# A change to a kernel

A Trainium2 kernel in Tile. Each change is traced through the code before it is run; then its result is given, and at the end why.

## The inputs

From the reference program:

~~~python
D_MODEL = 1024
BATCH = 1
SEQ = 128
DEPTH = 2
DEC_BATCH = 1
DEC_SEQ = 512
PAST_LEN = 128
GRID_W = 64
ROPE_BASE = 10000.0
EPS = 1e-6
Q_BLOCK = 128
H_A = 4
DK_A = 64
DV_A = 128
GATE_RANK = 16
GATE_TAU = 16.0
CHUNK = 64
W_A = H_A * DV_A
H_B = 8
Q_RANK = 384
KV_RANK = 256
NOPE_B = 64
ROPE_B = 32
V_B = 64
QK_B = NOPE_B + ROPE_B
W_B = H_B * V_B
H_C = 4
D_C = 64
W_C = H_C * 2 * D_C
D_FF = 4 * D_MODEL
N_BRANCH = 3
IN_WIDTHS = (H_A * DK_A, H_A * DK_A, W_A, W_A, 2 * GATE_RANK, Q_RANK, KV_RANK, ROPE_B, H_C * 2 * D_C, H_C * 2 * D_C, W_C, N_BRANCH * D_MODEL)
IN_COLS = sum(IN_WIDTHS)
kernel_name = 'hybrid_gla_mla_diff_prefix_dit_step'
~~~

The reference program's inputs, by name, type and shape:

~~~text
x_prompt: float32 [1, 128, 1024]
x_sample: float32 [1, 512, 1024]
state_gla: float32 [1, 2, 2, 4, 64, 128]
cache_mla_ckv: float32 [1, 2, 128, 256]
cache_mla_krope: float32 [1, 2, 128, 32]
cache_diff_k: float32 [1, 2, 128, 4, 2, 64]
cache_diff_v: float32 [1, 2, 128, 4, 128]
c: float32 [1, 1024]
c_ctx: float32 [1024]
w_mod: float32 [2, 1024, 6144]
b_mod: float32 [2, 6144]
g_norm1: float32 [2, 1024]
g_norm2: float32 [2, 1024]
w_in: float32 [2, 1024, 6848]
w_gla_a2: float32 [2, 2, 16, 256]
b_gla_a: float32 [2, 2, 256]
g_gla_out: float32 [2, 128]
g_mla_qa: float32 [2, 384]
g_mla_kva: float32 [2, 256]
w_mla_uq: float32 [2, 384, 768]
w_mla_uk: float32 [2, 256, 512]
w_mla_uv: float32 [2, 256, 512]
g_mla_q: float32 [2, 96]
g_mla_k: float32 [2, 96]
g_diff_q: float32 [2, 64]
g_diff_k: float32 [2, 64]
lam_qk: float32 [2, 4, 64]
g_diff_sub: float32 [2, 128]
w_o_gla: float32 [2, 512, 1024]
w_o_mla: float32 [2, 512, 1024]
w_o_diff: float32 [2, 512, 1024]
w_out: float32 [2, 1024, 1024]
w_mlp1: float32 [2, 1024, 4096]
w_mlp2: float32 [2, 4096, 1024]
~~~

## The kernel

This version passes the check below. Parts that the changes do not touch are left out, as marked.

~~~python
import math
from contextlib import ExitStack, contextmanager
import numpy as np
import concourse.bacc as bacc
import concourse.bass as bass
import concourse.tile as tile
from concourse import mybir
from concourse.bass_utils import run_bass_kernel_spmd
F32 = mybir.dt.float32
F32R = mybir.dt.float32r
I32 = mybir.dt.int32
U8 = mybir.dt.uint8
AF = mybir.ActivationFunctionType
ALU = mybir.AluOpType
AX = mybir.AxisListType
PSUM = bass.MemoryType.PSUM
DRAM = bass.MemoryType.DRAM
D = 1024
DEPTH = 2
NL = 512
NP = 128
T = NL + NP
EPS = 1e-6
GRID_W = 64
HALVES = ((0, 256), (256, 640))
PARTS = (((0, 256, 0),), ((256, 512, 0), (512, 640, 1)))
LEVELS = (64, 32, 16, 8, 4, 2)
VEC = 32
TAGS = {
# ... lines 30 to 35 left out
    "ya": ("gla", 2), "yb": ("yb", 2), "yc": ("dif", 3), "pd0": ("dif", 4), "pd1": ("dif", 2), "gth": ("gth", 3),
    "qdn": ("lat", 5), "kvn": ("lat", 5), "junk": ("lat", 1), "ckvc": ("lat", 1), "latp": ("lat", 2),
    "latq": ("latT", 6), "latk": ("latT", 4),
    "gla_q": ("gla", 1), "gla_k": ("gla", 1), "gla_es": ("gla", 1), "gla_p": ("gla", 10), "gla_v": ("gla", 5),
    "wa2": ("gla", 1), "aT": ("gla", 2), "gla_t0": ("gla", 2), "gla_t1": ("gla", 2),
    "gla_t2": ("gla", 2), "gla_A": ("gla", 2), "gla_o": ("gla", 2),
    **{f"gla_z{h}": ("gla", 1) for h in LEVELS},
    "mla_sq": ("mla", 1), "mla_v": ("mla", 6), "mla_kn": ("mla", 6), "mla_qn": ("mla", 5),
    "mla_pp": ("mla", 1), "mla_qh": ("mla", 2), "mla_ql": ("mla", 2), "mla_kh": ("mla", 2), "mla_kl": ("mla", 2),
    "pt": ("att", 4), "mla_th": ("mla", 2), "mla_tl": ("mla", 2), "mla_tmp": ("mla", 1), "mla_tmp2": ("mla", 1),
    "rt1_32": ("tab", 1), "rt2_32": ("tab", 1), "rt1_64": ("dif", 1), "rt2_64": ("dif", 1),
    "tabdq": ("dif", 1), "tabdk": ("dif", 1), "df_q": ("dif", 5), "df_k": ("dfr", 5), "df_v": ("dif", 10),
    "df_sq": ("dif", 1), "df_qh": ("dif", 2), "df_ql": ("dif", 2), "df_kh": ("dif", 2), "df_kl": ("dif", 2),
    "df_kc": ("dif", 2), "df_vc": ("dif", 2), "df_at": ("dif", 3), "df_pp0": ("dif", 1), "df_pp1": ("dif", 1),
    "df_atp": ("dif", 2), "df_ysq": ("dif", 1), "df_yn": ("dif", 2),
    "yin": ("mrg", 2), "yh": ("mrg", 4), "yl": ("mrg", 4), "th": ("mrg", 2), "mh": ("mo", 8), "ml": ("mo", 8),
    "xin": ("xin", 2), "mjunk": ("mj", 1), "uh": ("mlp", 8), "ul": ("mlp", 8), "relu": ("mlp", 3),
}
PSB = {"pm": {"condb": 1, "g": 4}, "pgla": {"g": 2, "go": 4, "gt": 2}, "patt": {"g": 3, "sc": 2, "y": 1}}
ROW = 448
class Net:
    def __init__(self, nc, tc, a):
        self.nc, self.tc, self.a = nc, tc, a
    def S(self, shape, dt, name):
        pool, bufs = TAGS[name] if name in TAGS else ("small", 2)
        return self.pools[pool].tile(list(shape), dt, name=name, tag=name, bufs=bufs)
    def P(self, shape, name):
        if name == "t":
            name = "g"
        return self.ps.tile(list(shape), F32, name=name, tag=name, bufs=PSB[self.psn][name])
    def load_w(self, src, shape, eng=None):
        nc = self.nc
        raw = self.S(shape, F32, "wraw")
        nc.sync.dma_start(raw, src)
        hi = self.S(shape, F32R, "whi")
        lo = self.S(shape, F32R, "wlo")
        nc.scalar.copy(hi, raw)
        (eng or nc.vector).tensor_tensor(lo, raw, hi.bitcast(F32), op=ALU.subtract)
        return hi, lo
    def mm3(self, out, wh, wl, xh, xl, first, last):
        mm = self.nc.tensor.matmul
        mm(out, wh, xh, start=first, stop=False)
        mm(out, wh, xl, start=False, stop=False)
        mm(out, wl, xh, start=False, stop=last)
    def gemm(self, out, ws, hs, c0, c1):
        n = len(hs)
        for k in range(n):
            (wh, wl), (xh, xl) = ws[k], hs[k]
            self.mm3(out, wh, wl, xh[:, c0:c1], xl[:, c0:c1], k == 0, k == n - 1)
    def gemm_nat(self, out, ws, hs, t0):
        n = len(hs)
        for k in range(n):
            (wh, wl), (xh, xl) = ws[k], hs[k]
            self.mm3(out, xh[:, t0:t0 + 128], xl[:, t0:t0 + 128], wh, wl, k == 0, k == n - 1)
    def rsqrt(self, out, ss, inv_n, n):
        nc = self.nc
        v = self.S([128, n], F32, f"rq_v{n}")
        nc.vector.tensor_scalar(v, ss, inv_n, EPS, op0=ALU.mult, op1=ALU.add)
        t = self.S([128, n], F32, f"rq_t{n}")
        nc.vector.tensor_scalar(t.bitcast(I32), v.bitcast(I32), 1, None, op0=ALU.logical_shift_right)
        nc.vector.tensor_scalar(out.bitcast(I32), t.bitcast(I32), -1.0, float(0x5F3759DF), op0=ALU.mult, op1=ALU.add)
        for _ in range(3):
            nc.vector.tensor_tensor(t, out, out, op=ALU.mult)
            nc.vector.scalar_tensor_tensor(t, t, -0.5, v, op0=ALU.mult, op1=ALU.mult)
            nc.vector.scalar_tensor_tensor(out, t, 1.5, out, op0=ALU.add, op1=ALU.mult)
    def split(self, src, n_free, hi, lo):
        nc = self.nc
        nc.scalar.copy(hi, src)
        nc.vector.tensor_tensor(lo, src, hi.bitcast(F32), op=ALU.subtract)
    def fill(self, n):
        while n > 0 and self.fillq:
            if next(self.fillq[0], self) is self:
                self.fillq.pop(0)
            else:
                n -= 1
    @staticmethod
    def drain(g):
        for _ in g:
            pass
    def consts(self):
        nc, a = self.nc, self.a
        C = lambda shape, name, dt=F32: self.cst.tile(list(shape), dt, name=name)
        self.ident = C([128, 128], "ident")
        nc.sync.dma_start(self.ident, a["ident"])
        self.vec = C([128, DEPTH, VEC], "vec")
        nc.sync.dma_start(self.vec, a["vec"])
        self.bmod = C([128, DEPTH, 48], "bmod")
        nc.sync.dma_start(self.bmod, a["bmod"])
        self.one = C([128, 1], "one")
        nc.vector.memset(self.one, 1.0)
        self.modv = [C([128, 48, 2], f"modv{l}") for l in range(DEPTH)]
        self.moda = [C([128, 48, 2], f"moda{l}") for l in range(DEPTH)]
    def consts2(self):
        nc, a = self.nc, self.a
        C = lambda shape, name, dt=F32: self.cst.tile(list(shape), dt, name=name)
        self.tri = C([128, 128], "tri")
        nc.sync.dma_start(self.tri, a["tri"])
        self.mask = C([128, len(LEVELS), 128], "mask", U8)
        for i in range(len(LEVELS)):
            m = self.S([128, 128], F32, "maskf")
            nc.sync.dma_start(m, a["mask"][:, i])
            nc.vector.tensor_copy(self.mask[:, i], m)
        self.rope = C([128, 4, 192], "rope")
        nc.sync.dma_start(self.rope, a["rope"])
    def cond(self):
        nc = self.nc
        if self.csil is None:
            self.csil = self.cst.tile([128, 16], F32, name="csil")
            nc.sync.dma_start(self.csil, self.a["cond"])
            th = self.S([128, 16], F32, "cth")
            nc.scalar.activation(th, self.csil, AF.Tanh, scale=0.5)
            nc.vector.scalar_tensor_tensor(self.csil, th, 1.0, self.csil, op0=ALU.add, op1=ALU.mult)
            nc.vector.tensor_scalar(self.csil, self.csil, 0.5, None, op0=ALU.mult)
        cb = self.P([128, 16, 128], "condb")
        for j in range(16):
            nc.tensor.matmul(cb[:, j], self.csil[:, j:j + 1].to_broadcast([128, 128]), self.ident)
        self.condb = cb.rearrange("p (s j) n -> p s (j n)", s=2)
    def mod_tile(self, l, i):
        nc = self.nc
        w = self.S([128, 1024], F32, "wraw")
        nc.sync.dma_start(w, self.a["wmod"][l, i])
        for s in range(2):
            junk = self.S([128, 1024], F32, "mjunk")
            nc.vector.tensor_tensor_reduce(
                out=junk, in0=w, in1=self.condb[:, s], scale=1.0, scalar=0.0,
                op0=ALU.mult, op1=ALU.add, accum_out=self.modv[l][:, i, s:s + 1])
        if i % 8 == 7:
            self.mod_fin(l, i // 8)
    def mod_tile_pe(self, i):
        nc = self.nc
        w = self.S([128, 8, 128], F32, "wraw")
        nc.sync.dma_start(w, self.a["wmods"][i])
        p = self.P([128, 512], "g")
        for k in range(8):
            nc.tensor.matmul(p[:, 0:2], w[:, k], self.csil[:, k::8], start=(k == 0), stop=(k == 7))
        nc.scalar.copy(self.modv[0][:, 8 + i], p[:, 0:2])
        if i == 7:
            self.mod_fin(0, 1)
    def mod_fin(self, l, kind):
        nc = self.nc
        sl = slice(kind * 8, kind * 8 + 8)
        nc.vector.tensor_tensor(
            self.moda[l][:, sl], self.modv[l][:, sl],
            self.bmod[:, l, sl].unsqueeze(2).to_broadcast([128, 8, 2]), op=ALU.add)
        if kind in (1, 4):
            g0 = 0 if kind == 1 else 8
            nc.vector.scalar_tensor_tensor(
                self.moda[l][:, sl], self.moda[l][:, sl], 1.0,
                self.vec[:, l, g0:g0 + 8].unsqueeze(2).to_broadcast([128, 8, 2]), op0=ALU.add, op1=ALU.mult)
        if kind == 2:
            nc.vector.tensor_scalar(self.moda[l][:, sl], self.moda[l][:, sl], 0.5, None, op0=ALU.mult)
    def mod_some(self, n):
        for _ in range(n):
            if self.pending:
                self.mod_tile(*self.pending.pop(0))
    def stat_begin(self):
        self.sq = self.S([128, T], F32, "sqacc")
        self.sq_first = {0: True, 1: True}
    def stat_add(self, x, half):
        nc = self.nc
        c0, c1 = HALVES[half]
        if self.sq_first[half]:
            nc.scalar.activation(self.sq[:, c0:c1], x[:, c0:c1], AF.Square)
            self.sq_first[half] = False
            return
        t = self.S([128, 384], F32, "sqt")
        nc.scalar.activation(t[:, :c1 - c0], x[:, c0:c1], AF.Square)
        nc.vector.tensor_tensor(self.sq[:, c0:c1], self.sq[:, c0:c1], t[:, :c1 - c0], op=ALU.add)
    def norm(self, l, which, xs):
        nc = self.nc
        oa, ob = (8, 0) if which == 0 else (32, 24)
        hh = [self.S([128, T], F32R, "hh") for k in range(8)]
        hl = [self.S([128, T], F32R, "hl") for k in range(8)]
        for half, (c0, c1) in enumerate(HALVES):
# ... lines 210 to 218 left out
            for k in range(8):
# ... lines 220 to 227 left out
                nc.scalar.copy(hh[k][:, c0:c1], t[:, :n])
                (nc.gpsimd if k % 2 else nc.vector).tensor_tensor(
                    hl[k][:, c0:c1], t[:, :n], hh[k][:, c0:c1].bitcast(F32), op=ALU.subtract)
        return list(zip(hh, hl))
# ... lines 232 to 249 left out
    def rope_tables(self, which):
        nc = self.nc
        for nm, g0, n, o in which:
            cs = self.S([128, 4, 2, n], F32, f"tab{nm}")
            g = self.row[:, g0:g0 + n]
            nc.gpsimd.tensor_tensor(
                cs[:, :, 0], self.rope[:, :, o:o + n], g.unsqueeze(1).to_broadcast([128, 4, n]), op=ALU.mult)
            q = n // 4
            gs = g.rearrange("p (a b c) -> p a b c", a=2, b=2)
            for tt in range(4):
                sv = self.rope[:, tt, o + n:o + 2 * n].rearrange("p (a b c) -> p a b c", a=2, b=2)
                dv = cs[:, tt, 1].rearrange("p (a b c) -> p a b c", a=2, b=2)
                for b in range(2):
                    nc.gpsimd.tensor_tensor(dv[:, :, b], sv[:, :, b], gs[:, :, 1 - b], op=ALU.mult)
            self.tab[nm] = cs
    def rotate(self, out, x, tab, tt, grp, n, eng):
# ... lines 266 to 278 left out
    def proj_tail(self, l, h):
        nc = self.nc
        w = [self.load_w(self.a["wn2"][l, j], [128, 4, 192]) for j in range(2)]
        ws = [(w[k // 4][0][:, k % 4], w[k // 4][1][:, k % 4]) for k in range(8)]
        self.qdn = [self.S([128, 384], F32, "qdn") for t in range(5)]
        self.krn = self.S([128, 5, 32], F32, "krn")
        self.aan = self.S([128, 5, 33], F32, "aan")
        nc.vector.memset(self.aan[:, :, 32:33], 1.0)
        for tt in range(5):
            p = self.P([128, 512], "g")
            self.gemm_nat(p[:, :192], ws, h, tt * 128)
            nc.scalar.copy(self.qdn[tt][:, 256:384], p[:, 0:128])
            nc.vector.tensor_copy(self.krn[:, tt], p[:, 128:160])
            nc.vector.tensor_copy(self.aan[:, tt, 0:32], p[:, 160:192])
        nc.sync.dma_start(self.a["o_kr"][l], self.krn[:, 4])
    def proj_nat(self, l, idx, h, outs):
        nc = self.nc
        w = [self.load_w(self.a["wn"][l, idx, j], [128, 4, 256]) for j in range(2)]
        ws = [(w[k // 4][0][:, k % 4], w[k // 4][1][:, k % 4]) for k in range(8)]
        for tt in range(5):
            p = self.P([128, 512], "g")
            self.gemm_nat(p[:, :256], ws, h, tt * 128)
            nc.scalar.copy(outs[tt], p[:, :256])
            yield
# ... lines 303 to 336 left out
    def gla_r(self, l, h, js):
        nc = self.nc
        for j in js:
            w = self.load_w(self.a["wfm"][l, 4 + j], [128, 8, 128])
            ws = [(w[0][:, k], w[1][:, k]) for k in range(8)]
            for c0, c1 in HALVES:
                p = self.P([128, 512], "g")
                n = c1 - c0
                self.gemm(p[:, :n], ws, h, c0, c1)
                t = self.S([128, 384], F32, "gth")
                nc.scalar.activation(t[:, :n], p[:, :n], AF.Tanh, scale=0.5)
                nc.vector.scalar_tensor_tensor(t[:, :n], t[:, :n], 1.0, p[:, :n], op0=ALU.add, op1=ALU.mult)
                nc.sync.dma_start(self.yr[:, j, c0:c1], t[:, :n])
                yield
# ... lines 351 to 401 left out
    def gla_chunk(self, l, c):
# ... lines 403 to 406 left out
        A = self.S([128, 4, 128], F32, "gla_A")
        def lv(ap, h):
            return ap.rearrange("p a (n u h) -> p a n u h", u=2, h=h)
        for li, h in enumerate(LEVELS + (1,)):
            n = 64 // h
            dt = self.S([128, 4, 128], F32, "gla_t0")
            mid = lv(pi, h)[:, :, :, 0, h - 1:h].to_broadcast([128, 4, n, h])
            d5, f5 = lv(dt, h), lv(pf, h)
            for hd in range(1):
                nc.gpsimd.tensor_tensor(d5[:, :, :, 1], f5[:, :, :, 1], mid, op=ALU.subtract)
                nc.gpsimd.tensor_tensor(d5[:, :, :, 0], mid, f5[:, :, :, 0], op=ALU.subtract)
            nc.scalar.activation(dt, dt, AF.Exp)
            kt = self.S([128, 4, 128], F32, "gla_t1")
            qt = self.qz[h] if h > 1 else self.S([128, 4, 128], F32, "gla_t2")
            k5, q5 = lv(kt, h), lv(qt, h)
            ki, qi = lv(k, h), lv(q, h)
            for r, u in ((0, 1), (64, 0)):
                rs = slice(r, r + 64)
                nc.vector.tensor_tensor(q5[rs, :, :, u], qi[rs, :, :, u], d5[rs, :, :, u], op=ALU.mult)
                if h == 1:
                    nc.scalar.mul(q5[rs, :, :, 1 - u], qi[rs, :, :, 1 - u], 2.0)
                    nc.gpsimd.memset(k5[rs, :, :, u], 0.0)
                    nc.vector.tensor_copy(k5[rs, :, :, 1 - u], ki[rs, :, :, 1 - u])
            if h > 1:
# ... lines 431 to 434 left out
            if li == 0:
                nc.scalar.copy(A, p)
            else:
                nc.vector.copy_predicated(A, self.mask[:, li - 1].unsqueeze(1).to_broadcast([128, 4, 128]), p)
        if c < 4:
            ei = self.S([128, 4, 128], F32, "gla_t0")
            nc.gpsimd.tensor_tensor(
                ei[64:128], pi[64:128, :, 127:128].to_broadcast([64, 4, 128]), pf[64:128], op=ALU.subtract)
            nc.scalar.activation(ei[64:128], ei[64:128], AF.Exp)
# ... lines 444 to 446 left out
        for hd in range(4):
            nc.tensor.matmul(o[:, hd], A[:, hd], self.v[c][:, hd * 128:hd * 128 + 128], start=True, stop=(c == 4))
            if c < 4:
                nc.tensor.matmul(o[:, hd], ei[:, hd], self.st[c][:, hd], start=False, stop=True)
        sq = self.S([128, 4, 128], F32, "gla_o")
        nc.scalar.activation(sq, o, AF.Square)
# ... lines 453 to 464 left out
        nc.sync.dma_start(self.yd[0][:, :, cs], y)
    def gla_chunks(self, l):
        self.qz = {}
        for h in LEVELS:
            z = self.S([128, 4, 128], F32, f"gla_z{h}")
            zv = z.rearrange("p a (n u h) -> p a n u h", u=2, h=h)
            nc = self.nc
            nc.gpsimd.memset(zv[0:64, :, :, 0], 0.0)
            nc.gpsimd.memset(zv[64:128, :, :, 1], 0.0)
            self.qz[h] = z
        for c in range(5):
            self.gla_chunk(l, c)
            self.fill(3)
    def mla_down(self, l, h):
        nc = self.nc
        self.kvn = [self.S([128, 256], F32, "kvn") for t in range(5)]
        self.drain(self.proj_nat(l, 2, h, self.kvn))
        self.drain(self.proj_nat(l, 3, h, [q[:, 0:256] for q in self.qdn]))
    def mla_latent(self, l):
        nc = self.nc
        ss = self.S([128, 3, 5], F32, "mla_ss")
        for tt in range(5):
            for i, (src, n) in enumerate(((self.qdn[tt], 384), (self.kvn[tt], 256), (self.krn[:, tt], 32))):
                j = self.S([128, 384], F32, "junk")
                nc.scalar.activation(j[:, :n], src, AF.Square, accum_out=ss[:, i, tt:tt + 1])
        self.sskr = self.S([128, 6], F32, "sskr")
        nc.vector.tensor_copy(self.sskr[:, 0:4], ss[:, 2, 0:4])
# ... lines 492 to 501 left out
        for i in range(5):
            isq = i < 3
            src, f = (self.qdn, i) if isq else (self.kvn, i - 3)
            g = self.vec[:, l, (17 if isq else 20) + f:][:, 0:1]
            n = T if isq else T + 128
            hi = self.S([128, n], F32R, "latq" if isq else "latk")
            lo = self.S([128, n], F32R, "latq" if isq else "latk")
            p = self.P([128, 4, 128], "t")
            for tt in range(4):
# ... lines 511 to 524 left out
            if isq:
                self.qdT.append((hi, lo))
            else:
                self.ckvT.append((hi, lo))
                nc.sync.dma_start(self.a["o_ckv"][l, :, f], f32)
        self.krg = self.S([128, 6, 32], F32, "krg")
        krc = self.S([128, 32], F32, "krc")
        nc.sync.dma_start(krc, self.a["krc"][l])
        j = self.S([128, 384], F32, "junk")
        nc.scalar.activation(j[:, :32], krc, AF.Square, accum_out=self.sskr[:, 4:5])
        gk = self.row[:, 160:192]
        for tt in range(4):
            self.rotate(self.krg[:, tt:tt + 1], self.krn[:, tt:tt + 1], "mk", tt, 1, 32, nc.gpsimd)
        nc.gpsimd.tensor_tensor(self.krg[:, 4], krc, gk, op=ALU.mult)
        nc.gpsimd.tensor_tensor(self.krg[:, 5], self.krn[:, 4], gk, op=ALU.mult)
    def mla_keys(self, l, grp):
        nc = self.nc
# ... lines 542 to 549 left out
        rq = self.S([128, 5, 4], F32, "mla_rq")
        self.up[grp] = (qn, kn, rq)
        for kt in range(6):
            p = self.P([128, 512], "g")
# ... lines 554 to 603 left out
    def softmax(self, sc, rq, out, tag):
        nc = self.nc
        nm = self.S([128, 1], F32, f"sm_m")
        ax = AX.XY if len(sc.shape) == 3 else AX.X
        nc.vector.tensor_reduce(out=nm, in_=sc, axis=ax, op=ALU.max, negate=True)
        b = self.S([128, 1], F32, f"sm_b")
        nc.vector.tensor_tensor(b, nm, rq, op=ALU.mult)
        s = self.S([128, 1], F32, f"sm_s{tag}")
        nc.scalar.activation(out, sc, AF.Exp, bias=b, scale=rq, accum_out=s)
        return s
# ... lines 614 to 658 left out
    def mla_values_dot(self, hd, qp, pts, pv):
# ... lines 660 to 662 left out
        for k0 in (0, 2, 4):
# ... lines 664 to 675 left out
            for i in range(nk):
                kt = k0 + i
                vw = self.vv[kt][:, pr, 2 * e:2 * e + 2].rearrange("p a b -> p (a b)")
                nc.tensor.matmul(o, vw, th[:, i * 256:i * 256 + 256], start=(kt == 0), stop=False)
                nc.tensor.matmul(o, vw, tl[:, i * 256:i * 256 + 256], start=False, stop=(kt == 4))
    def mla_prompt(self, grp, hd, stk, pp):
        nc = self.nc
        qh, ql, kh, kl = stk
        sc = self.P([128, 512], "t")
        self.mm3(sc[:, 0:128], qh[:, 512:640], ql[:, 512:640], kh[:, 640:768], kl[:, 640:768], True, True)
        s = self.softmax(sc[:, 0:128], self.up[grp][2][:, 4, hd:hd + 1], pp, 0)
        rs = self.S([128, 1], F32, "sm_r")
        nc.vector.reciprocal(rs, s)
        nc.vector.tensor_scalar(pp, pp, rs, None, op0=ALU.mult)
    def mla_prompt_dot(self, pr, pp, yb):
# ... lines 691 to 699 left out
        for e in range(2):
            vw = self.vv[5][:, pr, 2 * e:2 * e + 2].rearrange("p a b -> p (a b)")
            cs = slice(e * 128, e * 128 + 128)
            nc.tensor.matmul(pv[:, cs], vw, th[:, cs], start=True, stop=False)
            nc.tensor.matmul(pv[:, cs], vw, tl[:, cs], start=False, stop=True)
        for e in range(2):
            main, oth = (0, 64) if e == 0 else (64, 0)
            cs = slice(e * 128, e * 128 + 128)
            tmp = self.S([128, 128], F32, "mla_tmp2")
# ... lines 709 to 711 left out
    def mla_attend(self, l):
# ... lines 713 to 717 left out
        for i, (g, hd, qp) in enumerate(steps):
# ... lines 719 to 725 left out
                pts[i + 1] = self.mla_scores(*n, stk[n[:2]])
            if hd % 2 == 0 and qp == 0:
                yb = self.S([128, T], F32, "yb")
                pp = self.S([128, 2, 128], F32, "mla_pp")
            if qp == 0:
                pv = self.P([128, 512], "y")
                self.mla_prompt(g, hd, stk[g, hd], pp[:, hd % 2])
            self.mla_values_dot(hd, qp, pts.pop(i), pv)
            if g == 0 and hd >= 2:
                for _ in range(4):
                    next(ups, None)
            else:
                self.fill(1)
            if qp == 1:
                main, oth = (0, 64) if hd % 2 == 0 else (64, 0)
                tmp = self.S([128, 512], F32, "mla_tmp")
                nc.scalar.copy(tmp[main:main + 64], pv[oth:oth + 64])
                nc.vector.tensor_tensor(
                    yb[main:main + 64, 0:512], pv[main:main + 64], tmp[main:main + 64], op=ALU.add)
                if hd % 2:
                    self.mla_prompt_dot(hd // 2, pp, yb)
                    nc.sync.dma_start(self.yd[1][:, g * 2 + hd // 2], yb)
                if (g, hd) == (0, 3):
                    self.mla_values(l, 1)
    def diff_proj(self, l, ch, i, h):
        r = [self.S([128, 256], F32, f"df_{'qkv'[i]}") for t in range(5)]
        self.raw[ch, i] = r
        return self.proj_nat(l, 4 + ch * 3 + i, h, r)
    def diff_prep(self, l, ch, i):
        nc = self.nc
        x = self.raw[ch, i]
        tab, g0 = (("dq", 0), ("dk", 64))[i]
        ss = self.S([128, 5, 4], F32, "df_ss")
        for tt in range(5):
            sq = self.S([128, 4, 64], F32, "df_sq")
            x4 = x[tt].rearrange("p (a b) -> p a b", a=4)
            nc.gpsimd.tensor_tensor(sq, x4, x4, op=ALU.mult)
            nc.vector.tensor_reduce(out=ss[:, tt], in_=sq, axis=AX.X, op=ALU.add)
        r = self.S([128, 5, 4], F32, "df_r")
        self.rsqrt(r.rearrange("p b c -> p (b c)"), ss.rearrange("p b c -> p (b c)"), 1.0 / 64, 20)
        for tt in range(5):
            x4 = x[tt].rearrange("p (a b) -> p a b", a=4)
            if tt < 4:
                self.rotate(x4, x4, tab, tt, 4, 64, nc.vector if i == 0 else nc.gpsimd)
            else:
                nc.vector.tensor_tensor(
                    x4, x4, self.row[:, g0:g0 + 64].unsqueeze(1).to_broadcast([128, 4, 64]), op=ALU.mult)
# ... lines 773 to 779 left out
        nc.vector.tensor_scalar(rq, r, 0.125, None, op0=ALU.mult)
        self.rqd[ch] = rq
    def diff_heads(self, q, k, hd, kc):
        nc = self.nc
# ... lines 784 to 800 left out
    def diff_scores(self, hd, qp, stk, rq, s0):
        qh, ql, kh, kl = stk
        As = []
        for qt in (2 * qp, 2 * qp + 1):
            cs = slice(qt * 128, qt * 128 + 128)
            ps_, ss_ = [], []
            for c in range(2):
# ... lines 808 to 812 left out
                pt = self.S([128, T], F32, f"pd{c}")
                ss_.append(self.softmax(sc[:, :, 0:320], rq[:, qt, hd * 2 + c:hd * 2 + c + 1],
                                        pt.rearrange("p (a b) -> p a b", a=2), c))
                ps_.append(pt)
# ... lines 817 to 838 left out
    def diff_prompt(self, hd, stk, rq, s0):
# ... lines 840 to 842 left out
        for c in range(2):
# ... lines 844 to 847 left out
            pt = self.S([128, 128], F32, f"df_pp{c}")
            ss_.append(self.softmax(sc[:, 0:128], rq[:, 4, hd * 2 + c:hd * 2 + c + 1], pt, c))
            pps.append(pt)
        self.diff_mix(pps[0], pps[1], ss_, s0)
        p = self.P([128, 512], "t")
# ... lines 853 to 856 left out
    def diff_next(self, l, h):
        for i in (1, 0):
            yield from self.diff_proj(l, 1, i, h)
            self.diff_prep(l, 1, i)
        yield from self.diff_proj(l, 1, 2, h)
        self.nc.sync.dma_start(self.a["o_dv"][l, :, 256:512], self.raw[1, 2][4])
    def diff_attend(self, l, h):
        nc = self.nc
        steps = [(ch, hd, qp) for ch in range(2) for hd in range(2) for qp in range(2)]
        kcs, vcs, stk, s0, pts = {}, {}, {}, {}, {}
        def load(ch):
            kcs[ch] = self.S([128, 2, 128], F32, "df_kc")
            nc.sync.dma_start(kcs[ch], self.a["kdc"][l, :, ch * 2:ch * 2 + 2])
            vcs[ch] = self.S([128, 256], F32, "df_vc")
            nc.sync.dma_start(vcs[ch], self.a["vdc"][l, :, ch * 256:ch * 256 + 256])
        def head(ch, hd):
            stk[ch, hd] = self.diff_heads(self.raw[ch, 0], self.raw[ch, 1], hd, kcs[ch])
            s0[ch, hd] = self.S([128, 4], F32, "df_s0")
        def scores(ch, hd, qp):
            return self.diff_scores(hd, qp, stk[ch, hd], self.rqd[ch], s0[ch, hd])
        load(0)
        head(0, 0)
        pts[0] = scores(0, 0, 0)
        nxt = self.diff_next(l, h)
        for i, (ch, hd, qp) in enumerate(steps):
            if qp == 0 and i + 2 < len(steps):
                n = steps[i + 2][:2]
                if n == (1, 0):
                    next(nxt)
                    load(1)
                head(*n)
            if i + 1 < len(steps):
                pts[i + 1] = scores(*steps[i + 1])
            v = self.raw[ch, 2]
            if hd == 0 and qp == 0:
                s_p = self.S([128, 2], F32, "df_sp")
                yc = [self.S([128, T], F32, "yc") for _ in range(2)]
                ats = []
            if qp == 0:
                py = self.P([128, 4, 128], "y")
                ats.append(self.diff_prompt(hd, stk[ch, hd], self.rqd[ch], s_p[:, hd:hd + 1]))
            self.diff_dot(hd, qp, pts.pop(i), v[0:4] + [vcs[ch]], py)
            if ch == 0:
                for _ in range(5):
                    next(nxt, None)
            else:
                self.fill(2)
            if qp == 1:
                self.diff_out(l, py, s0[ch, hd], 4, [yc[hd]])
            if hd == 1 and qp == 1:
                yp = self.P([128, 2, 128], "t")
                for e in range(2):
                    nc.tensor.matmul(yp[:, e], ats[e], v[4][:, e * 128:e * 128 + 128])
                self.diff_out(l, yp, s_p, 2, yc)
                for e in range(2):
                    nc.sync.dma_start(self.yd[2][:, ch * 2 + e], yc[e])
    def diff_mix(self, p0, p1, ss_, s0):
        nc = self.nc
        nc.vector.tensor_copy(s0, ss_[0])
        rt = self.S([128, 1], F32, "df_rt")
        nc.vector.reciprocal(rt, ss_[1])
        nc.vector.tensor_scalar(rt, rt, ss_[0], self.nlam, op0=ALU.mult, op1=ALU.mult)
        nc.vector.scalar_tensor_tensor(p0, p1, rt, p0, op0=ALU.mult, op1=ALU.add)
    def diff_out(self, l, py, s0, n, out):
        nc = self.nc
        yn = self.S([128, 4, 128], F32, "df_yn")
        nc.scalar.copy(yn[:, :n], py)
        r0 = self.S([128, n], F32, f"df_r0{n}")
        nc.vector.reciprocal(r0, s0)
        sq = self.S([128, 4, 128], F32, "df_ysq")
        nc.scalar.activation(sq[:, :n], yn[:, :n], AF.Square)
        ss = self.S([128, n], F32, f"df_yss{n}")
        nc.vector.tensor_reduce(out=ss, in_=sq[:, :n], axis=AX.X, op=ALU.add)
        nc.vector.tensor_tensor(ss, ss, r0, op=ALU.mult)
        nc.vector.tensor_tensor(ss, ss, r0, op=ALU.mult)
        r = self.S([128, n], F32, f"df_yr{n}")
        self.rsqrt(r, ss, 1.0 / 128, n)
        nc.vector.tensor_tensor(r, r, r0, op=ALU.mult)
        nc.vector.tensor_tensor(yn[:, :n], yn[:, :n], r.unsqueeze(2).to_broadcast([128, n, 128]), op=ALU.mult)
        p = self.P([128, 512], "t")
        for i in range(n):
            nc.tensor.transpose(p[:, i * 128:i * 128 + 128], yn[:, i], self.ident)
        if n == 4:
            nc.scalar.mul(out[0][:, 0:512], p, self.gsub)
        else:
            for i in range(n):
                nc.scalar.mul(out[i][:, 512:640], p[:, i * 128:i * 128 + 128], self.gsub)
    def gates(self, l, b, m, h):
        w = self.load_w(self.a["wfm"][l, 8 + b * 8 + m], [128, 8, 128])
        ws = [(w[0][:, k], w[1][:, k]) for k in range(8)]
        res = []
        for c0, c1 in HALVES:
            p = self.P([128, 512], "g")
            self.gemm(p[:, :c1 - c0], ws, h, c0, c1)
            res.append(p)
        return res
    def gates_early(self, l, b, h, ms):
        nc = self.nc
        for m in ms:
            self.early.add((b, m))
            w = self.load_w(self.a["wfm"][l, 8 + b * 8 + m], [128, 8, 128])
            ws = [(w[0][:, k], w[1][:, k]) for k in range(8)]
            for c0, c1 in HALVES:
                n = c1 - c0
                p = self.P([128, 512], "g")
                self.gemm(p[:, :n], ws, h, c0, c1)
                t = self.S([128, 384], F32, "gth")
                nc.scalar.activation(t[:, :n], p[:, :n], AF.Tanh, scale=0.5)
                nc.sync.dma_start(self.gd[b][:, m, c0:c1], t[:, :n])
                yield
    def merge(self, l, b, h):
        nc = self.nc
        ys = []
        for j in range(4):
            y = self.S([128, T], F32, "yin")
            nc.sync.dma_start(y, self.yd[b][:, j])
            yh = self.S([128, T], F32R, "yh")
            yl = self.S([128, T], F32R, "yl")
            self.split(y, T, yh, yl)
            ys.append((yh, yl))
        outs = []
        if b == 0:
            self.mg = [self.S([128, T], F32, "x") for m in range(8)]
        mg = self.mg
        for m in range(8):
            if m % 2 == 0:
                wo = self.load_w(self.a["wo"][l, b, m // 2], [128, 2, 4, 128])
            ws = [(wo[0][:, m % 2, k], wo[1][:, m % 2, k]) for k in range(4)]
            t = mg[m] if b == 0 else self.S([128, T], F32, "th")
            if (b, m) in self.early:
                nc.sync.dma_start(t, self.gd[b][:, m])
            else:
                for p, (c0, c1) in zip(self.gates(l, b, m, h), HALVES):
                    nc.scalar.activation(t[:, c0:c1], p[:, :c1 - c0], AF.Tanh, scale=0.5)
            if b == 2:
                mh = self.S([128, T], F32R, "mh")
                ml = self.S([128, T], F32R, "ml")
                outs.append((mh, ml))
            for i, (c0, c1) in enumerate(HALVES):
                n = c1 - c0
                p = self.P([128, 512], "g")
                self.gemm(p[:, :n], ws, ys, c0, c1)
                nc.vector.scalar_tensor_tensor(t[:, c0:c1], t[:, c0:c1], 1.0, p[:, :n], op0=ALU.add, op1=ALU.mult)
                if b:
                    nc.gpsimd.tensor_tensor(mg[m][:, c0:c1], mg[m][:, c0:c1], t[:, c0:c1], op=ALU.add)
                if b == 2:
                    self.split(mg[m][:, c0:c1], n, mh[:, c0:c1], ml[:, c0:c1])
            self.mod_some(1)
        return outs
    def add_res(self, l, kind, m, half, p, src, dst):
        c0 = HALVES[half][0]
        for p0, p1, s in PARTS[half]:
            self.nc.vector.scalar_tensor_tensor(
                dst[:, p0:p1], p[:, p0 - c0:p1 - c0], self.moda[l][:, kind * 8 + m, s:s + 1], src[:, p0:p1],
                op0=ALU.mult, op1=ALU.add)
    def order(self, skew):
        out = [(m, i) for m in range(8 - skew) for i in range(2)]
        out += [(m, 0) for m in range(8 - skew, 8)] + [(m, 1) for m in range(8 - skew, 8)]
        return out
    def out_proj(self, l, ms, xsrc):
        self.stat_begin()
        xs = [self.S([128, T], F32, "x") for k in range(8)]
        wts, xin = {}, {}
        for m, i in self.order(2):
            if m not in wts:
                w = self.load_w(self.a["wout"][l, m], [128, 8, 128])
                wts[m] = [(w[0][:, k], w[1][:, k]) for k in range(8)]
                xin[m] = self.S([128, T], F32, "xin")
                self.nc.sync.dma_start(xin[m], xsrc(m))
            c0, c1 = HALVES[i]
            p = self.P([128, 512], "g")
            self.gemm(p[:, :c1 - c0], wts[m], ms, c0, c1)
            self.add_res(l, 2, m, i, p, xin[m], xs[m])
            self.stat_add(xs[m], i)
        return xs
    def mlp(self, l, xs, h, last):
        nc = self.nc
        for j in range(4):
            hid = []
            for i in range(8):
                w = self.load_w(self.a["w1"][l, j * 8 + i], [128, 8, 128])
                ws = [(w[0][:, k], w[1][:, k]) for k in range(8)]
                uh = self.S([128, T], F32R, "uh")
                ul = self.S([128, T], F32R, "ul")
                for c0, c1 in HALVES:
                    n = c1 - c0
                    p = self.P([128, 512], "g")
                    self.gemm(p[:, :n], ws, h, c0, c1)
                    r = self.S([128, 384], F32, "relu")
                    nc.scalar.activation(r[:, :n], p[:, :n], AF.Relu)
                    nc.scalar.activation(uh[:, c0:c1], r[:, :n], AF.Square)
                    nc.gpsimd.tensor_tensor(r[:, :n], r[:, :n], r[:, :n], op=ALU.mult)
                    nc.vector.tensor_tensor(ul[:, c0:c1], r[:, :n], uh[:, c0:c1].bitcast(F32), op=ALU.subtract)
                hid.append((uh, ul))
                self.mod_some(1)
            wts = {}
            if j == 3 and not last:
                self.stat_begin()
            for m, i in self.order(2 if j == 3 else 0):
                if m not in wts:
                    w = self.load_w(self.a["w2"][l, j, m], [128, 8, 128])
                    wts[m] = [(w[0][:, k], w[1][:, k]) for k in range(8)]
                c0, c1 = HALVES[i]
                p = self.P([128, 512], "g")
                self.gemm(p[:, :c1 - c0], wts[m], hid, c0, c1)
                self.add_res(l, 5, m, i, p, xs[m], xs[m])
                if j == 3 and not last:
                    self.stat_add(xs[m], i)
                if j == 3:
                    dst = self.a["o_x"][:, m] if last else self.xs_dram[:, m]
                    nc.sync.dma_start(dst[:, c0:c1], xs[m][:, c0:c1])
    @contextmanager
    def pool(self, *names, side=None, space=None):
        with ExitStack() as st:
            kw = {} if space is None else {"space": space}
            for n in names:
                p = st.enter_context(self.tc.tile_pool(name=n, bufs=1, side=side, reuse_waits="tile", **kw))
                self.pools[n] = p
            yield p
    def psum(self, name):
        st = ExitStack()
        self.ps = st.enter_context(self.pool(name, space=PSUM))
        self.psn = name
        return st
    def run(self):
        nc, tc, a = self.nc, self.tc, self.a
        self.pools, self.csil = {}, None
        with ExitStack() as top:
            op = top.enter_context
            self.cst = op(tc.tile_pool(name="cst", bufs=1))
            dr = op(tc.tile_pool(name="dr", bufs=1, space=DRAM))
            op(self.pool("small", "tab", "w", "h"))
            self.xs_dram = dr.tile([128, 8, T], F32, name="xs_dram")
            self.gd = [dr.tile([128, 8, T], F32, name=f"gd{b}") for b in range(2)]
            self.yr = dr.tile([128, 4, T], F32, name="yr")
            self.yd = [dr.tile([128, 4, T], F32, name=f"yd{b}") for b in range(3)]
            self.consts()
            xp, nx = ExitStack(), ExitStack()
            xp.enter_context(self.pool("x"))
            nx.enter_context(self.pool("nrm", "mj"))
            pm = self.psum("pm")
            self.cond()
            for i in range(8):
                self.mod_tile(0, i)
                self.mod_tile_pe(i)
            xs = [self.S([128, T], F32, "x") for k in range(8)]
# ... lines 1103 to 1108 left out
            for l in range(DEPTH):
                h = self.norm(l, 0, xs)
                for st in (nx, xp, pm):
                    st.close()
                xs, xp, nx, pm = self.layer(l, h)
            for st in (nx, xp, pm):
                st.close()
    def layer(self, l, h):
        nc, tc, a = self.nc, self.tc, self.a
        self.tables(l)
        self.ghalf = self.S([128, 1], F32, "ghalf")
        nc.vector.tensor_scalar(self.ghalf, self.vec[:, l, 16:17], 0.5, None, op0=ALU.mult)
        self.gsub = self.S([128, 1], F32, "gsub")
        nc.vector.tensor_scalar(self.gsub, self.vec[:, l, 24:25], 1.0 - self.lam_init, None, op0=ALU.mult)
        self.gqk = self.S([96, 1], F32, "gqk")
        nc.vector.tensor_tensor(self.gqk, self.vec[0:96, l, 22:23], self.vec[0:96, l, 23:24], op=ALU.mult)
        self.fillq, self.early, self.up, self.raw, self.rqd = [], set(), {}, {}, {}
        fl, lat, latT, mla = ExitStack(), ExitStack(), ExitStack(), ExitStack()
        fl.enter_context(self.pool("gth", side="right"))
        lat.enter_context(self.pool("lat", side="right"))
        latT.enter_context(self.pool("latT"))
        ps = self.psum("patt")
        self.fillq.append(self.gla_r(l, h, range(4)))
        self.fillq.append(self.gates_early(l, 0, h, range(8)))
        self.fillq.append(self.gates_early(l, 1, h, range(8)))
        self.proj_tail(l, h)
        self.mla_down(l, h)
        self.fill(4)
        self.mla_latent(l)
        lat.close()
        mla.enter_context(self.pool("yb", "att", "mla"))
        self.fill(1)
        self.drain(self.mla_keys(l, 0))
        self.fill(1)
        self.mla_values(l, 0)
        self.fill(2)
        self.mla_attend(l)
        for st in (mla, latT, ps):
            st.close()
        dfr, gla, dif = ExitStack(), ExitStack(), ExitStack()
        dfr.enter_context(self.pool("dfr", side="right"))
        gla.enter_context(self.pool("gla"))
        ps = self.psum("pgla")
        self.gla_gates(l)
# ... lines 1153 to 1157 left out
        self.gla_state(l)
        self.fill(2)
        self.gla_chunks(l)
        self.drain(self.diff_proj(l, 0, 1, h))
        for st in (gla, ps):
            st.close()
        dif.enter_context(self.pool("dif"))
        ps = self.psum("patt")
        self.rope_tables((("dq", 0, 64, 0), ("dk", 64, 64, 0)))
        self.drain(self.diff_proj(l, 0, 0, h))
        self.diff_prep(l, 0, 1)
        self.diff_prep(l, 0, 0)
        self.drain(self.diff_proj(l, 0, 2, h))
        nc.sync.dma_start(self.a["o_dv"][l, :, 0:256], self.raw[0, 2][4])
        self.fill(2)
        self.diff_attend(l, h)
        for st in (dif, ps, dfr):
            st.close()
        for g in self.fillq:
            g.close()
        fl.close()
        pm = self.psum("pm")
        xp, mo, mj, nrm, xin, mrg = (ExitStack() for _ in range(6))
        self.pending = [(l, i) for i in range(16, 48)]
        if l + 1 < DEPTH:
            self.pending += [(l + 1, i) for i in range(16)]
        mj.enter_context(self.pool("mj", side="right"))
        xp.enter_context(self.pool("x"))
        mo.enter_context(self.pool("mo"))
        mrg.enter_context(self.pool("mrg"))
        self.cond()
        self.merge(l, 0, h)
        self.merge(l, 1, h)
        ms = self.merge(l, 2, h)
        mrg.close()
        nrm.enter_context(self.pool("nrm"))
        xin.enter_context(self.pool("xin"))
        xs = self.out_proj(l, ms, (lambda m: a["x"][:, m]) if l == 0 else (lambda m: self.xs_dram[:, m]))
        xin.close()
        h = self.norm(l, 1, xs)
        for st in (nrm, mo):
            st.close()
        nx = ExitStack()
        nx.enter_context(self.pool("nrm"))
        with self.pool("mlp"):
            self.mlp(l, xs, h, l + 1 == DEPTH)
        mj.close()
        return xs, xp, nx, pm
def _rope_tables():
    t = np.arange(NL)
    row, col = (t // GRID_W).astype(np.float32), (t % GRID_W).astype(np.float32)
    def tab(dim):
        nf = dim // 4
        inv = (np.float32(10000.0) ** (-np.arange(nf, dtype=np.float32) / np.float32(nf))).astype(np.float32)
        c, s = [], []
        for pos in (row, col):
            ang = (pos[:, None] * inv[None, :]).astype(np.float32)
            co, si = np.cos(ang).astype(np.float32), np.sin(ang).astype(np.float32)
            c += [co, co]
            s += [-si, si]
        return np.concatenate(c, 1), np.concatenate(s, 1)
    cd, sd = tab(64)
    cm, sm = tab(32)
    full = np.concatenate([cd, sd, cm, sm], 1)
    return np.ascontiguousarray(full.reshape(4, 128, 192).transpose(1, 0, 2))
def _level_masks():
    s, t = np.arange(128)[:, None], np.arange(128)[None, :]
    out = []
    for h in LEVELS[1:] + (1,):
        same = (s // (2 * h)) == (t // (2 * h))
        out.append(same if h == 1 else same & ((s // h) != (t // h)))
    return np.ascontiguousarray(np.stack(out, 1).astype(np.float32))
def _ktile(w, n):
    *b, k, m = w.shape
    return np.moveaxis(w.reshape(*b, k // 128, 128, m), -3, -2)
def _cols(w, n):
    *b, k, m = w.shape
    t = w.reshape(*b, k // 128, 128, m // n, n)
    nb = len(b)
    return np.ascontiguousarray(t.transpose(*range(nb), nb + 2, nb + 1, nb, nb + 3))
def _layout(i):
# ... lines 1239 to 1253 left out
    for c in range(2):
        for o in (2240, 2752, 3264):
            ch.append(w[:, :, o + c * 256:o + c * 256 + 256])
    ch = np.stack(ch, 1)
    d["wn"] = np.ascontiguousarray(ch.reshape(DEPTH, 10, 2, 4, 128, 256).transpose(0, 1, 2, 4, 3, 5))
# ... lines 1259 to 1292 left out
    st = g["state_gla"][0]
    d["state"] = np.ascontiguousarray(st.transpose(0, 1, 3, 2, 4).reshape(DEPTH, 128, 4, 128))
    d["ckvc"] = np.ascontiguousarray(g["cache_mla_ckv"][0].transpose(0, 2, 1).reshape(DEPTH, 2, 128, 128).transpose(0, 2, 1, 3))
    d["krc"] = np.ascontiguousarray(g["cache_mla_krope"][0])
    kd = g["cache_diff_k"][0].reshape(DEPTH, 128, 4, 128)
    d["kdc"] = np.ascontiguousarray(kd.transpose(0, 3, 2, 1))
    d["vdc"] = np.ascontiguousarray(g["cache_diff_v"][0].reshape(DEPTH, 128, 512))
    d["ident"] = np.eye(128, dtype=f)
    d["tri"] = np.triu(np.full((128, 128), 1.0 / 16.0, f))
    d["mask"] = _level_masks()
    d["rope"] = _rope_tables()
    return d
TCKW = {}
_OUTS = {
    "o_x": (128, 8, T), "o_st": (DEPTH, 128, 4, 128), "o_ckv": (DEPTH, 128, 2, 128),
    "o_kr": (DEPTH, 128, 32), "o_dk": (DEPTH, 128, 512), "o_dv": (DEPTH, 128, 512),
}
def _build(nc, tc, a):
    Net(nc, tc, a).run()
def _unlayout(r):
    x = r["o_x"].transpose(1, 0, 2).reshape(D, T).T
    st = r["o_st"].reshape(DEPTH, 2, 64, 4, 128).transpose(0, 1, 3, 2, 4)[None]
    ckv = r["o_ckv"].transpose(0, 3, 2, 1).reshape(1, DEPTH, 128, 256)
    return (
        np.ascontiguousarray(x[NL:])[None], np.ascontiguousarray(x[:NL])[None], np.ascontiguousarray(st),
        np.ascontiguousarray(ckv), r["o_kr"][None], r["o_dk"].reshape(1, DEPTH, 128, 4, 2, 64),
        r["o_dv"].reshape(1, DEPTH, 128, 4, 128))
def kernel(**inputs):
    d = _layout(inputs)
    nc = bacc.Bacc("TRN2", target_bir_lowering=False, num_devices=1)
    a = {}
    for k, v in d.items():
        a[k] = nc.dram_tensor(k, v.shape, mybir.dt.from_np(v.dtype), kind="ExternalInput").ap()
    for k, s in _OUTS.items():
        a[k] = nc.dram_tensor(k, s, F32, kind="ExternalOutput").ap()
    with tile.TileContext(nc) as tc:
        _build(nc, tc, a)
    r = run_bass_kernel_spmd(nc, [d], core_ids=[0]).results[0]
    return _unlayout(r)
~~~

## The check

Each version is built for the chip and then run in the instruction-level simulator with its race detector on. The run must end, and the outputs must be finite and agree with the reference within bounds. A version can fail by a data race, a semaphore race, a deadlock, NaN or inf, wrong values, a read of memory that it has not written, or a refusal by the build. The simulator fills memory that was never written with NaN and refuses most reads of bytes that still belong to an earlier tile. Tile gives a tile its slot at its first write; tiles of one tag take their slots in the order in which the code first writes them, while other ready work may be reordered; a deadlock over slots is found when the kernel is built. The race detector takes semaphore waits and drains, with what follows from them, as order. Queue order serves between TensorE's matmuls and transposes, except in the row-tile case below; on another engine it does not order a compute instruction's write after an earlier compute instruction's read, whatever the distance. It also counts as data races, when nothing orders them, two engines on one PSUM bank and 32-partition quadrant, reads included; two matmuls from different row tiles of one tiling mode into one bank and quadrant; and two Pool instructions in which different Q7 cores both read or both write the same 16 partitions, the cores being counted from each operand's start partition. A wait on an engine's compute instruction covers its earlier compute instructions. Most reads of SBUF or PSUM bytes last written under another tensor's name are refused, padding included.

## Change 1, to the kernel above

~~~diff
--- before.py
+++ after.py
@@ -49,7 +49,7 @@
     "df_kc": ("dif", 2), "df_vc": ("dif", 2), "df_at": ("dif", 3), "df_pp0": ("dif", 1), "df_pp1": ("dif", 1),
     "df_atp": ("dif", 2), "df_ysq": ("dif", 1), "df_yn": ("dif", 2),
     "yin": ("mrg", 2), "yh": ("mrg", 4), "yl": ("mrg", 4), "th": ("mrg", 2), "mh": ("mo", 8), "ml": ("mo", 8),
-    "xin": ("xin", 2), "mjunk": ("mj", 1), "uh": ("mlp", 8), "ul": ("mlp", 8), "relu": ("mlp", 3),
+    "xin": ("xin", 2), "mjunk": ("mj", 1), "mjunkp": ("mj", 1), "uh": ("mlp", 8), "ul": ("mlp", 8), "relu": ("mlp", 3),
 }
 PSB = {"pm": {"condb": 1, "g": 4}, "pgla": {"g": 2, "go": 4, "gt": 2}, "patt": {"g": 3, "sc": 2, "y": 1}}
 ROW = 448
@@ -150,12 +150,16 @@
         for j in range(16):
             nc.tensor.matmul(cb[:, j], self.csil[:, j:j + 1].to_broadcast([128, 128]), self.ident)
         self.condb = cb.rearrange("p (s j) n -> p s (j n)", s=2)
-    def mod_tile(self, l, i):
+    def mod_tile(self, l, i, pool=False):
         nc = self.nc
         w = self.S([128, 1024], F32, "wraw")
         nc.sync.dma_start(w, self.a["wmod"][l, i])
         for s in range(2):
-            junk = self.S([128, 1024], F32, "mjunk")
+            junk = self.S([128, 1024], F32, "mjunkp" if pool else "mjunk")
+            if pool:
+                nc.gpsimd.tensor_tensor(junk, w, self.condb[:, s], op=ALU.mult)
+                nc.scalar.activation(junk, junk, AF.Identity, accum_out=self.modv[l][:, i, s:s + 1])
+                continue
             nc.vector.tensor_tensor_reduce(
                 out=junk, in0=w, in1=self.condb[:, s], scale=1.0, scalar=0.0,
                 op0=ALU.mult, op1=ALU.add, accum_out=self.modv[l][:, i, s:s + 1])
@@ -184,10 +188,10 @@
                 self.vec[:, l, g0:g0 + 8].unsqueeze(2).to_broadcast([128, 8, 2]), op0=ALU.add, op1=ALU.mult)
         if kind == 2:
             nc.vector.tensor_scalar(self.moda[l][:, sl], self.moda[l][:, sl], 0.5, None, op0=ALU.mult)
-    def mod_some(self, n):
+    def mod_some(self, n, pool=False):
         for _ in range(n):
             if self.pending:
-                self.mod_tile(*self.pending.pop(0))
+                self.mod_tile(*self.pending.pop(0), pool)
     def stat_begin(self):
         self.sq = self.S([128, T], F32, "sqacc")
         self.sq_first = {0: True, 1: True}
@@ -474,7 +478,7 @@
             self.qz[h] = z
         for c in range(5):
             self.gla_chunk(l, c)
-            self.fill(3)
+            self.fill(FG)
     def mla_down(self, l, h):
         nc = self.nc
         self.kvn = [self.S([128, 256], F32, "kvn") for t in range(5)]
@@ -735,7 +739,7 @@
                 for _ in range(4):
                     next(ups, None)
             else:
-                self.fill(1)
+                self.fill(FM)
             if qp == 1:
                 main, oth = (0, 64) if hd % 2 == 0 else (64, 0)
                 tmp = self.S([128, 512], F32, "mla_tmp")
@@ -900,7 +904,7 @@
                 for _ in range(5):
                     next(nxt, None)
             else:
-                self.fill(2)
+                self.fill(FD)
             if qp == 1:
                 self.diff_out(l, py, s0[ch, hd], 4, [yc[hd]])
             if hd == 1 and qp == 1:
@@ -963,6 +967,7 @@
                 t = self.S([128, 384], F32, "gth")
                 nc.scalar.activation(t[:, :n], p[:, :n], AF.Tanh, scale=0.5)
                 nc.sync.dma_start(self.gd[b][:, m, c0:c1], t[:, :n])
+                self.mid = c0 == 0
                 yield
     def merge(self, l, b, h):
         nc = self.nc
@@ -1001,7 +1006,7 @@
                     nc.gpsimd.tensor_tensor(mg[m][:, c0:c1], mg[m][:, c0:c1], t[:, c0:c1], op=ALU.add)
                 if b == 2:
                     self.split(mg[m][:, c0:c1], n, mh[:, c0:c1], ml[:, c0:c1])
-            self.mod_some(1)
+            self.mod_some(1, (b, m % 2) in MP)
         return outs
     def add_res(self, l, kind, m, half, p, src, dst):
         c0 = HALVES[half][0]
@@ -1060,6 +1065,8 @@
                 p = self.P([128, 512], "g")
                 self.gemm(p[:, :c1 - c0], wts[m], hid, c0, c1)
                 self.add_res(l, 5, m, i, p, xs[m], xs[m])
+                if i:
+                    self.mod_some(1)
                 if j == 3 and not last:
                     self.stat_add(xs[m], i)
                 if j == 3:
@@ -1087,7 +1094,7 @@
             dr = op(tc.tile_pool(name="dr", bufs=1, space=DRAM))
             op(self.pool("small", "tab", "w", "h"))
             self.xs_dram = dr.tile([128, 8, T], F32, name="xs_dram")
-            self.gd = [dr.tile([128, 8, T], F32, name=f"gd{b}") for b in range(2)]
+            self.gd = [dr.tile([128, 8, T], F32, name=f"gd{b}") for b in range(3)]
             self.yr = dr.tile([128, 4, T], F32, name="yr")
             self.yd = [dr.tile([128, 4, T], F32, name=f"yd{b}") for b in range(3)]
             self.consts()
@@ -1122,7 +1129,7 @@
         nc.vector.tensor_scalar(self.gsub, self.vec[:, l, 24:25], 1.0 - self.lam_init, None, op0=ALU.mult)
         self.gqk = self.S([96, 1], F32, "gqk")
         nc.vector.tensor_tensor(self.gqk, self.vec[0:96, l, 22:23], self.vec[0:96, l, 23:24], op=ALU.mult)
-        self.fillq, self.early, self.up, self.raw, self.rqd = [], set(), {}, {}, {}
+        self.mid, self.fillq, self.early, self.up, self.raw, self.rqd = False, [], set(), {}, {}, {}
         fl, lat, latT, mla = ExitStack(), ExitStack(), ExitStack(), ExitStack()
         fl.enter_context(self.pool("gth", side="right"))
         lat.enter_context(self.pool("lat", side="right"))
@@ -1131,6 +1138,7 @@
         self.fillq.append(self.gla_r(l, h, range(4)))
         self.fillq.append(self.gates_early(l, 0, h, range(8)))
         self.fillq.append(self.gates_early(l, 1, h, range(8)))
+        self.fillq.append(self.gates_early(l, 2, h, range(8)))
         self.proj_tail(l, h)
         self.mla_down(l, h)
         self.fill(4)
@@ -1171,16 +1179,19 @@
         nc.sync.dma_start(self.a["o_dv"][l, :, 0:256], self.raw[0, 2][4])
         self.fill(2)
         self.diff_attend(l, h)
+        self.fill(FE)
+        while self.mid:
+            self.fill(1)
+        for g in self.fillq:
+            g.close()
         for st in (dif, ps, dfr):
             st.close()
-        for g in self.fillq:
-            g.close()
         fl.close()
         pm = self.psum("pm")
         xp, mo, mj, nrm, xin, mrg = (ExitStack() for _ in range(6))
-        self.pending = [(l, i) for i in range(16, 48)]
+        self.pending = [(l, i) for i in range(16, 48)] if l == 0 else []
         if l + 1 < DEPTH:
-            self.pending += [(l + 1, i) for i in range(16)]
+            self.pending += [(l + 1, i) for i in range(48)]
         mj.enter_context(self.pool("mj", side="right"))
         xp.enter_context(self.pool("x"))
         mo.enter_context(self.pool("mo"))
@@ -1302,6 +1313,8 @@
     d["mask"] = _level_masks()
     d["rope"] = _rope_tables()
     return d
+FM, FG, FD, FE = 1, 3, 2, 0
+MP = ()
 TCKW = {}
 _OUTS = {
     "o_x": (128, 8, T), "o_st": (DEPTH, 128, 4, 128), "o_ckv": (DEPTH, 128, 2, 128),
~~~

### Trace

1. The diff, in its order.
- TAGS: adds `mjunkp` to pool `mj`.
- `mod_tile`: adds a Pool/ScalarE branch behind `pool`.
- `mod_some`: passes `pool` through.
- `gla_chunks`, `mla_attend` and `diff_attend`: constants become `FG`, `FM`, `FD`.
- `gates_early`: sets `self.mid` before each yield.
- `merge`: passes `(b, m % 2) in MP`.
- `mlp`: adds `mod_some(1)` after each second-half `add_res`.
- `run`: `gd` gets a third DRAM tile.
- `layer`: initialises `mid`; queues `gates_early(l, 2, ...)`; after `diff_attend` runs `fill(FE)`, finishes a half-done gate and closes the generators earlier; `pending` in layer 0 takes all 48 tiles of layer 1, and in layer 1 it is empty.
- Globals: `FM, FG, FD, FE = 1, 3, 2, 0` and `MP = ()`.

2. Does the Pool branch break a hardware rule? `nc.gpsimd.tensor_tensor(junk, w, self.condb[:, s], ...)` would read PSUM from Pool, which the Trainium skill's PSUM page forbids. The branch needs `pool` true. `merge` passes `(b, m % 2) in ()`, which is False, and both the old and the new call in `mlp` use the default. The branch is never traced, so `mjunkp` never gets a tile. The globals sit below the class but are bound before `kernel` is called. `FM`, `FG` and `FD` equal the old literals.

3. Do the modulation tiles arrive before their readers? Layer 0's pending list is (0,16..47), 32 tiles, then (1,0..47), 48 tiles: 80 in all.
- `merge` runs 3 x 8 = 24 trips and takes (0,16..39), kinds 2, 3 and 4 complete. `out_proj` reads kind 2, and the second norm comes after kinds 3 and 4.
- `mlp` j=0, first loop: 8 trips take (0,40..47); `mod_fin(0, 5)` is issued before the first `add_res(l, 5, ...)`.
- j=0, second loop: `if i` holds once per m, 8 trips, (1,0..7).
- j=1 takes (1,8..23), j=2 takes (1,24..39), j=3's first loop takes (1,40..47). The list is empty at 80 of 88 available trips.

Layer 1 reads `moda[1]` only after that. Each kind reaches `i % 8 == 7` once, so the 0.5 of kind 2 and the 1.0 of kinds 1 and 4 are applied once. Nothing is read unwritten here.

4. Are the buffers of those extra `mod_tile` calls live? `mjunk` is in `mj`, closed after `mlp`. `condb` belongs to `pm`, which `layer` returns open; it takes 16 x 128 x 4 = 8 KiB, four banks, and `g` takes the other four. VectorE reads `condb` while TensorE writes `g`, in different banks, so no bank conflict. `wraw` is shared with `load_w`, but a raw tile is finished by its copy and subtract; the skewed `wts` hold only `whi` and `wlo`. A raw tile held by `mod_tile` waits on VectorE's two reduces and `condb`, which was written long before. No circular wait follows.

5. Layer 1 still calls `cond()`, whose matmuls write a `condb` no one reads. Here that unread output is not a hazard; the tile is released with its writer.

6. Is `gd[2]` fully written before `merge` reads it? `merge` reads `self.gd[b][:, m]`, all 640 columns, if (2, m) is in `early`, and `early.add` precedes the first half. After a first-half yield `mid` is True; `while self.mid: self.fill(1)` resumes the same generator at the head of the queue, which writes columns 256..640 and sets `mid` False. If True, the head generator cannot be exhausted, so the loop ends after one trip. `gla_r` never sets it. When the queue ends, the last value is False. Every m in `early` therefore has both halves, under the name `gd2`, and Tile orders the DMA read after the DMA writes. Rows beyond are computed by `gates` as before, with the same `wfm` index 8 + 16 + m. `gd` has three entries now, so index 2 exists.

7. Pools during the added trips: `gth` closes at `fl.close()`, after the loop; `patt` is still open. Each trip allocates one `g` bank, fills it and reads it with ScalarE before its yield. The right side closes `dfr` and then `gth`, still last-in first-out. Moving `g.close()` ahead of it emits nothing.

8. Could a generator stopped between its halves hold `whi`/`wlo` while later `load_w` calls exhaust the slots? Its second-half matmul uses a later `g` tile, so loads between that need more slots at once than remain would make a circular wait. Printed fills: 4 + 1 + 1 + 2 = 8; `mla_attend` 12 gives 20 (16 steps, four using `ups`); +2 before the chunks gives 22; five chunks of 3 give 37; +2 gives 39; `diff_attend` adds 4 x 2 = 47. The old queue holds 8 + 16 + 16 = 40 trips.
On that count position 37 stops after a first half, at (1,6), and is held across the three `diff_proj` loads; 39 holds (1,7) across `diff_next`. The old version reaches the same states at the same places, as the new generator only begins at trip 41. From 40 to 47 all trips lie in `ch == 1`, where `nxt` (15 yields, 1 + 20 calls) is spent, so no foreign `load_w` falls between halves. Trip 47 ends after a first half of m=3 and the `mid` loop supplies 48.

9. Left-out lines of `layer` (between `gla_gates` and `gla_state`) may add fills, and the slot counts of `whi` are left out too. An even addition of at least four would put a new held half across `diff_proj`, where the old queue was empty. No printed line shows that; it remains the open risk.

10. SBUF tags do not grow; DRAM gains 128 x 8 x 640 x 4 bytes, 2.5 MiB. Values are computed by the same instructions, only earlier.

11. Forecast: the riskiest new access is `merge`'s read of `gd[2][:, m]`, closed by `while self.mid: self.fill(1)`; the remaining doubt is a slot deadlock depending on unseen fills. The version is expected to pass.

Verdict before the run: it passes the check (chance of passing: 82 in 100).

### Result

The version passed the check.

## Why change 1 passed

A near version produced NaN or inf:

~~~text
NonfiniteError: gd2_75 has 49152 nan elements, 60%
~~~

From that version to this one (the hunks that bear on the fault; 7 others are left out):

~~~diff
--- before.py
+++ after.py
@@ -964,4 +968,5 @@
                 nc.scalar.activation(t[:, :n], p[:, :n], AF.Tanh, scale=0.5)
                 nc.sync.dma_start(self.gd[b][:, m, c0:c1], t[:, :n])
+                self.mid = c0 == 0
                 yield
     def merge(self, l, b, h):
@@ -1123,5 +1130,5 @@
         self.gqk = self.S([96, 1], F32, "gqk")
         nc.vector.tensor_tensor(self.gqk, self.vec[0:96, l, 22:23], self.vec[0:96, l, 23:24], op=ALU.mult)
-        self.fillq, self.early, self.up, self.raw, self.rqd = [], set(), {}, {}, {}
+        self.mid, self.fillq, self.early, self.up, self.raw, self.rqd = False, [], set(), {}, {}, {}
         fl, lat, latT, mla = ExitStack(), ExitStack(), ExitStack(), ExitStack()
         fl.enter_context(self.pool("gth", side="right"))
@@ -1174,4 +1181,6 @@
         self.diff_attend(l, h)
         self.fill(FE)
+        while self.mid:
+            self.fill(1)
         for g in self.fillq:
             g.close()
~~~

The likeliest break was `merge` reading a half-written gate row. `gates_early` does `self.early.add((b, m))` before the first half and yields after each half, while `merge` then loads all 640 columns with `nc.sync.dma_start(t, self.gd[b][:, m])`. A generator closed between halves leaves columns 256..640 unwritten.

The near version closes the queue right after `self.fill(FE)`; its value of `FE` is not printed (here it is 0). Its message fits exactly: 128 x 384 = 49152 elements, and 49152 of 128 x 640 = 81920 is 60%, the second half of one `gd2` row. The fills printed for this version total 47; trips 1 to 40 serve the first three generators, so on that count trip 47 is the first half of m = 3 in branch 2 (m is likely; the message does not name it).

Here `self.mid = c0 == 0` and `while self.mid: self.fill(1)` run the second half before `g.close()`. The deciding rule comes from the code and the message: every column of a float32 DRAM tile that a DMA reads must have been written.

The modulation list is also safe: 80 tiles, 88 trips, all before layer 1 reads `moda[1]`. The Pool branch, illegal on PSUM by the skill's PSUM page, is dead under `MP = ()`.

On a chip. No chip run of this version is shown, and a pass in the simulator leaves that open.

The trace in hindsight. Step 6 decided it, with the count of 47 in step 8: the half-done gate is finished by the `mid` loop.

Step 9's "An even addition of at least four" holds for the three direct `diff_proj` drains, but it misses that two suffice for `diff_next`. Two more trips give 41 before `diff_attend`, and `diff_next`, which calls `diff_proj`, would then run with branch 2, m = 0 held between halves.

Steps 8 and 9 rested on left-out lines for the remaining fills and the `whi`/`wlo` slots. The near run shows that its own total ends after a first half, so that total is odd in the layer that failed. The pass settles the slot-deadlock doubt for the build, as a deadlock over slots would have shown there. The remaining recounts, 80 tiles in 88 trips, 8 KiB of `condb` and 2.5 MiB of `gd`, hold.

To carry over. When a generator that writes a buffer in two yielded halves can be closed early, and its consumer tests a flag set before the first half, count the trips to the close and check that a line completes any started pair.
